# A change to a kernel

A Trainium2 kernel in raw Bass. Each change is traced through the code before it is run; then its result is given, and at the end why.

## The inputs

From the reference program:

~~~python
D_MODEL = 1024
BATCH = 1
SEQ = 256
DEPTH = 2
N_META = 16
N_A_LAYERS = DEPTH // 2
N_B_LAYERS = DEPTH - N_A_LAYERS
POOL_WINDOWS = (2, 4, 8, 16)
POOL_GROUP = D_MODEL // len(POOL_WINDOWS)
SB_HEADS = 16
SB_HEAD_DIM = D_MODEL // SB_HEADS
Q_BLOCK = 128
PEER_HEADS = 8
PEER_N_KEYS = 128
PEER_N_EXPERTS = PEER_N_KEYS * PEER_N_KEYS
PEER_TOPK = 16
PEER_QUERY_DIM = 256
PEER_HALF = PEER_QUERY_DIM // 2
PEER_CHUNK = 16
EPS = 1e-6
DEPTH_2 = 1
MEM_LEN = 256
MOBA_HEADS = 8
MOBA_HEAD_DIM = 64
MOBA_BLOCK = 256
MOBA_TOPK = 3
MOBA_Q_CHUNK = 32
RET_HEADS = 4
RET_QK_DIM = 128
RET_V_DIM = 128
RET_CHUNK = 128
ROPE_BASE = 10000.0
MEM_HEADS = 4
MEM_HEAD_DIM = 128
REL_BUCKETS = 32
REL_MAX_DIST = 2048
D_FF = 2816
CONV_WIDTH = 3
NEG_INF = -1e30
MOBA_W = MOBA_HEADS * MOBA_HEAD_DIM
RET_QK_W = RET_HEADS * RET_QK_DIM
RET_V_W = RET_HEADS * RET_V_DIM
MEM_W = MEM_HEADS * MEM_HEAD_DIM
IN_SPLIT_AT = tuple(int(s) for s in np.cumsum(IN_SIZES)[:-1])
D_IN = int(sum(IN_SIZES))
def setup_inputs(seed=0):
    out = dict(first_inputs(seed))
    for name, value in second_inputs(seed + 1).items():
        if name != "x":
            out[name + "_2"] = value
    return out
def setup_inputs(seed=0):
    import zlib
    import numpy as np
    out = dict(_drawn_inputs(seed))
    spreads = {}
    factors = {'kv_norm': 2.816,
     'k_norm': 5.648,
     'q_norm': 5.212,
     'g_mix_2': 4.879,
     'ret_gn_gain_2': 8.0,
     'g_mem_2': 8.0,
     'g_ffn_2': 14.77,
     'conv_b_2': 15.024,
     'g_final_2': 8.096,
     'rel_bias_2': 3.389}
    for name, (base, spread) in spreads.items():
        noise = np.random.default_rng([zlib.crc32(name.encode()), seed]).standard_normal(out[name].shape)
        drawn = base * np.exp(spread * noise) if base else spread * noise
        out[name] = jnp.asarray(drawn.astype(out[name].dtype))
    for name, factor in factors.items():
        out[name] = (out[name] * factor).astype(out[name].dtype)
    return out
~~~

## The kernel

This version passes the check below. Parts that the changes do not touch are left out, as marked.

~~~python
from contextlib import ExitStack
import numpy as np
import concourse.bass as bass
from concourse import mybir
D = 1024
SEQ = 256
META = 16
LTOK = SEQ + META
DC = D // 128
EPS = 1e-6
NEG = -1e30
EXPERTS = 128 * 128
# ... lines 13 to 17 left out
R = 6
NU = 6
# ... lines 20 to 22 left out
TILES = [(0, 128), (128, 128), (256, META)]
UNITS = [("pool", 2), ("wq", 16), ("keys", 2),
# ... lines 25 to 28 left out
N_UNITS = sum(n for _, n in UNITS)
N_RING = N_UNITS - 6
# ... lines 31 to 33 left out
ORDER = ["pool", "wq"] + FRONT + ["mem_k", "mem_v", "vr", "gr", "va", "qr", "kr", "qa", "ka", "qm",
# ... lines 35 to 38 left out
PLAN_PE = [dict(kv=5, v=7, k=19, q=31, qe=36, kt=38, qt=41, stick=43, o=68, oe=72, f1=76, wq=77, wqe=82, qr=83, sc=85,
                wq2=85, wqe2=90, qr2=91, sc2=93),
           dict(kv=5, v=7, k=12, q=17, qe=22, kt=24, qt=27, stick=29, o=67, oe=71, f1=75, wq=76, wqe=81, qr=82, sc=84,
                wq2=84, wqe2=89, qr2=90, sc2=92)]
PLAN_DVE = [dict(kv=4, xT=6, kd=33, kn=35, qd=38, qn=40, stick=44, o=69, f1=74, topk=87, topk2=107, end=126),
            dict(kv=4, xT=6, kd=18, kn=20, qd=24, qn=26, stick=30, o=68, f1=73, topk=86, topk2=106, end=126)]
PLAN_ACT = [dict(kv=4, v=20, k=32, ks=34, kt=40, q=38, qs=39, qt=42, stick=44, o=69, f1=74, wq=80, wqe=83, sc=86, wq2=88,
                 wqe2=91, sc2=94, topk=87, topk2=107, end=126),
            dict(kv=4, v=13, k=18, ks=19, kt=26, q=24, qs=25, qt=28, stick=30, o=68, f1=73, wq=79, wqe=82, sc=85, wq2=87,
                 wqe2=90, sc2=93, topk=86, topk2=106, end=126)]
# ... lines 49 to 57 stand in the diff
    return (5 * 2 * H * 4 + 6 + 5 * H * 3) / pick_steps(H)
LAG = 2
Y_AT = 3
YR_AT = (4, 5)
# ... lines 62 to 83 left out
def program(nc, xin, metain, units, cols, cst, cs2, poolm, bc_rows, peer_u, peer_v, mem, rel, out):
# ... lines 85 to 93 left out
    with ctx:
# ... lines 95 to 97 left out
        def S(name):
            if name not in sems:
                sems[name] = ctx.enter_context(nc.semaphore(name))
            return sems[name]
        h = sb("h", [128, 3, D])
        hn = sb("hn", [128, 3, D])
        xT = sb("xT", [128, DC, LTOK])
        colc = sb("colc", [128, NCOL])
        cstc = sb("cstc", [128, NCST])
        ss = sb("ss", [128, 32])
        rs = sb("rs", [128, 32])
        zb = sb("zb", [128, 512], bf16)
        bcF = sb("bcF", [128, D])
# ... lines 111 to 120 left out
        A2W = 13840
# ... lines 122 to 126 left out
        wring = sb("wring", [128, R, 1024])
        a1 = sb("a1", [128, A1W])
        ug = a1[:, 0:NU * 1024].rearrange("p (n d) -> p n d", d=1024)
        vg = a1[:, NU * 1024:A1W].rearrange("p (n d) -> p n d", d=1024)
        a2 = sb("a2", [128, A2W])
        late = sb("late", [128, 4096])
# ... lines 133 to 164 left out
        acc = sb("acc", [128, D])
# ... lines 166 to 214 left out
        mrg = [a2[:, 0:1024], spare]
        memx = pw
        up_cv = a2[:, pw_at:pw_at + 1024].rearrange("p (b k t) -> p b k t", b=2, k=2)
        aT = a2[:, pw_at + 1024:pw_at + 1536].rearrange("p (b t) -> p b t", b=2)
        kmT = h[:, 2, :].rearrange("p (j t) -> p j t", t=SEQ)
        vmem = hn[:, 2, :].rearrange("p (t d) -> p t d", t=2)
        keys1 = [h[:, 2, :], hn[:, 2, :]]
        xflat = xT[:, :, :].rearrange("p c t -> p (c t)")
        zs = [[xflat[:, 0:1024], xflat[:, 1024:2048]], [a1[:, 4096 - 1024:4096], a1[:, 11264:12288]],
              [hn[:, 0, :], hn[:, 1, :]]]
        bcL = bcF[:, :]
        ps = ctx.enter_context(nc.psum_tensor("ps", [128, 8, 512], fp32))
# ... lines 227 to 233 left out
        U0, in_dram = {}, []
        for name in ORDER:
            U0[name] = len(in_dram)
            whole, off, n = PARTS[name] if name in PARTS else (name, 0, start_of[name][1])
            in_dram += range(start_of[whole][0] + off, start_of[whole][0] + off + n)
        KEYS0, KEYS1 = start_of["keys"][0], start_of["keysA"][0]
        apart = [k + m for k in (KEYS0, KEYS1, start_of["keysB"][0]) for m in range(2)]
# ... lines 241 to 260 stand in the diff
            AT[tag] = tuple(n_)
            n_ = [a + b for a, b in zip(n_, k)]
        def high(n):
            i = n - SPLIT0
# ... lines 265 to 288 left out
        def _(sp):
            for t, (c0, P) in enumerate(TILES[:2]):
                sp.dma_start(h[:, t, :], xin[c0:c0 + P, :]).then_inc(S("ld_h"), 16)
            sp.dma_start(h[0:META, 2, :], metain).then_inc(S("ld_h"), 16)
            sp.dma_start(poolP.rearrange("p g s t -> p (g s t)"), poolm).then_inc(S("ld_p"), 16)
            sp.dma_start(cstc[:, :], cst).then_inc(S("ld_c"), 16)
            sp.dma_start(colc[:, :], cols).then_inc(S("ld_c"), 16)
            for n in range(N_RING):
                if n == 2:
                    sp.dma_start(bcP, bc_rows[2:3, :].to_broadcast([128, D])).then_inc(S("ld_s"), 16)
                    sp.dma_start(bcF[:, :], bc_rows[0:1, :].to_broadcast([128, D])).then_inc(S("ld_f"), 16)
                    for m in range(2):
                        sp.dma_start(keys0[:, m * 1024:(m + 1) * 1024], units[KEYS0 + m, :, :]).then_inc(S("ld_k"), 16)
                if n == U0["wqA"]:
                    sp.dma_start(early[:, 0:128], cs2[:, CS2["flip"]:CS2["flip"] + 128]).then_inc(S("ld_e"), 16)
                    sp.dma_start(early[:, 128:896], cs2[:, CS2["bucket"]:NCS2]).then_inc(S("ld_e"), 16)
                    sp.dma_start(tsb[0:32, 0:8], rel).then_inc(S("ld_e"), 16)
                if n == SPLIT0 + R + AHEAD:
                    sp.wait_ge(S("w_used"), SPLIT0 + AHEAD)
                    sp.dma_start(late[:, 0:128], cs2[:, 0:128]).then_inc(S("ld_m"), 16)
# ... lines 309 to 322 stand in the diff
                        sp.dma_start(weights(n)[:, 0, :], units[in_dram[n], :, :]).then_inc(S("kept"), 16)
                    continue
                i = ring_no[n]
                if i >= R:
                    sp.wait_ge(S("w_used"), ring_units[i - R] + 1)
                sp.dma_start(wring[:, i % R, :], units[in_dram[n], :, :]).then_inc(S(f"w{i % R}"), 16)
            for t in range(2):
                for a in range(2):
                    sp.wait_ge(S("fin"), 2 * t + a + 1)
                    sp.dma_start(out[t * 128:(t + 1) * 128, half(a)], hn[:, t, half(a)]).then_inc(S("stored"), 16)
            sp.wait_ge(S("stored"), 64)
# ... lines 334 to 346 left out
        def _(g):
            g.memset(zb[:, :], 0.0).then_inc(S("zeroed"), 1)
            g.memset(ss[:, :], 1.0).then_inc(S("zeroed"), 1)
# ... lines 350 to 355 left out
                                     bass.IndirectOffsetOnAxis(ap=eidx[:, t, k:k + 1], axis=0))\
                    .then_inc(S(f"u{n % NU}"), 16)
            def row_v(t, k, n):
                if n >= NV and on_dve(n - NV):
# ... lines 360 to 365 stand in the diff
            for l in range(2):
                for t, base in gathers(l):
                    count = 16 if t == 2 else SLOTS
                    for k in range(count + V_BEHIND):
# ... lines 370 to 376 left out
        def _(pe):
            owed = {}
            def claim(*banks):
                for b in banks:
                    if b in owed:
                        pe.wait_ge(*owed.pop(b))
            def owe(sem, val, *banks):
                for b in banks:
                    owed[b] = (S(sem), val)
            unit_n = [0]
            def unit():
                n = unit_n[0]
                unit_n[0] += 1
                pe.wait_ge(*loaded(n))
                return weights(n)[:, 0, :]
            def used(ins):
                ins.then_inc(S("w_used"), 1)
            def transposes(tag, src, tiles, chunks=DC, tb=6):
                for n, t in enumerate(tiles):
                    P = TILES[t][1]
                    pe.wait_ge(S("x_ready"), AT[tag][2] + n + 1)
# ... lines 398 to 401 left out
                    last.then_inc(S("turned"), 1)
                    owe("turned_out", AT[tag][3] + n + 1, tb, tb + 1)
            def tokens_out(lhs, tiles, chunks, reader, b0=0, first=0, between=None):
                for n, t in enumerate(tiles):
                    claim(b0 + 2 * n, b0 + 2 * n + 1)
                for c in range(chunks):
                    w = unit()
                    for n, t in enumerate(tiles):
# ... lines 410 to 416 left out
                for n, t in enumerate(tiles):
                    owe(reader, first + n + 1, b0 + 2 * n, b0 + 2 * n + 1)
            def cols_out(J, N, reader, banks, first=0, between=None, c0=0, x=xT):
                for j in range(J):
                    w = unit()
                    b = banks[j % len(banks)]
                    claim(b)
# ... lines 424 to 430 left out
            def x_at(c, c0, P):
                return xT[:, c, c0:c0 + P]
            pe.wait_ge(S("zeroed"), 1)
            for _ in range(WARM):
# ... lines 435 to 437 left out
            pe.wait_ge(S("x_ready"), AT["n0"][2] + 3)
            for c in range(DC):
                e = slice(c * 128, (c + 1) * 128)
# ... lines 441 to 457 stand in the diff
                                                    xT[:, 4 * u + 2 * g + c, c0:c0 + P],
                                                    mix_w[u][:, (2 * g + c) * 256:(2 * g + c + 1) * 256],
                                                    start=c == 0, stop=c == 1)
                    if t == 2:
# ... lines 462 to 468 stand in the diff
                    nc.tensor.matmul(ps[0:P, 6 + j, :], zb[:, 0:P], zb[:, :], start=True, stop=False)
            def keep_warm(n, b):
                claim(b)
                for _ in range(n):
                    nc.tensor.matmul(ps[:, b, :], zb[:, 0:128], zb[:, :], start=True, stop=True)
            def turn_half(tag, t, tb, a, ready, done):
                claim(tb + a)
                pe.wait_ge(S("x_ready"), ready)
                for c in range(4):
                    last = nc.tensor.transpose(ps[:, tb + a, c * 128:(c + 1) * 128],
                                               hn[:, t, (4 * a + c) * 128:(4 * a + c + 1) * 128], ident)
                last.then_inc(S("turned"), 1)
                owe("turned_out", AT[tag][3] + done, tb + a)
            def sums_slot(P, k, n, vfill):
# ... lines 483 to 489 left out
                for j in range(2):
                    last = nc.tensor.matmul(ps[0:P, 6 + j, :], diag[:, pe_slots[n] % 4, 0:P],
                                            vg[:, k % NV, j * 512:(j + 1) * 512], start=False,
                                            stop=n == 16 + 4 * SLOTS - 1)
                last.then_inc(S("vsum"), 1)
            def sums_end(t, m):
# ... lines 496 to 498 left out
                for j in range(2):
                    e = slice(j * 512, (j + 1) * 512)
                    last = nc.tensor.matmul(ps[0:P, 6 + j, :], ident[0:P, 0:P],
                                            acc[:, e] if m in (3, 4) else h[0:P, t, e], start=False, stop=True)
# ... lines 503 to 506 left out
            def q_unit(w, j, a, b):
                for c in range(DC):
                    last = nc.tensor.matmul(ps[:, j % 2, a:b], w[:, c * 128:(c + 1) * 128], xT[:, c, a:b],
                                            start=c == 0, stop=c == DC - 1)
                return last
            def head_scores(hd, tiles):
                for t in tiles:
                    c0, P = TILES[t]
                    b, o = ((2, 0), (2, 256), (3, 0))[t]
                    if t != 1:
                        claim(b)
                    for j in (2 * hd, 2 * hd + 1):
                        last = nc.tensor.matmul(ps[0:P, b, o:o + 128], qT0[:, j % 4, c0:c0 + P],
                                                keys0[:, j * 128:(j + 1) * 128], start=True, stop=True)
                        o += 128
                last.then_inc(S("sc0_pe"), 1)
                if 1 in tiles:
                    owe("scB", hd + 1, 2)
                    owe("scM", hd + 1, 3)
            def head_unit(j):
                w = unit()
                claim(j % 2)
                used(q_unit(w, j, 0, LTOK))
                owe("q0_ev", j // 2 + 2, j % 2)
            def f0_turned(tag, t):
# ... lines 532 to 549 stand in the diff
                used(q_unit(w2[j], j, 128, LTOK))
                owe("q0_ev", 2, j)
# ... lines 552 to 562 stand in the diff
            for hd, a in HEAD_AT.items():
                first.to(a)
                head_unit(2 * hd)
                first.to(a + 4)
                head_unit(2 * hd + 1)
                first.to(a + 7)
                pe.wait_ge(S("q0_ev"), hd + 2)
                head_scores(hd, [0, 1, 2])
            first.to(SLOTS + LAG)
            sums_end(0, 1)
            sums_begin(META)
            for k in range(16):
                sums_slot(META, k, m_base + k, 16 * ((m_base + k) // NV + 1))
            sums_end(2, 2)
            def front(i, bg):
# ... lines 578 to 584 left out
                def pair():
# ... lines 586 to 588 left out
                    return weights(n, 2)
                def tok_turned(src, P, sem, val, done, reader, first, b=2):
                    pe.wait_ge(S(sem), val)
                    claim(b, b + 1)
# ... lines 593 to 597 left out
                def query_turned(b):
                    claim(b)
# ... lines 600 to 604 left out
                def query_half(hf, stage, end, turn_at, score_at):
                    for m in range(4):
                        b = 2 * hf + m // 2
                        w = pair()
                        if m % 2 == 0:
                            claim(b)
                        for c in range(DC):
                            last = nc.tensor.matmul(ps[:, b, m % 2 * 256:m % 2 * 256 + 256], xT[:, c, c0:c0 + 128],
                                                    w[:, :, c * 128:(c + 1) * 128], start=c == 0, stop=c == DC - 1)
                        last.then_inc(S("w_used"), 2)
                        if m % 2:
                            owe("q1_raw", 4 * i + b + 1, b)
                        if m == 2:
                            query_turned(2 * hf)
                        at(stage, m + 1, 4, end)
                    at(turn_at)
# ... lines 621 to 627 stand in the diff
                                                keys1[j // 8][:, (j % 8) * 128:(j % 8 + 1) * 128], start=True, stop=True)
                    last.then_inc(S("sc1_pe"), 1)
                    owe("sc1_ev", 2 * i + hf + 1, 2 * hf, 2 * hf + 1)
                hT = lambda t: hn[0:TILES[t][1], t, :]
                at("kv")
                transposes("kv" + X, hT, kvt, tb=2)
                at("v")
                pe.wait_ge(S("turned_out"), AT["kv" + X][3] + len(kvt))
                x_kv = lambda c, c0, P: xT[:, c, (128 if P == META else c0):(128 if P == META else c0) + P]
# ... lines 637 to 641 left out
                for n, t in enumerate(kvt):
# ... lines 643 to 652 left out
                claim(8, 9)
# ... lines 654 to 656 left out
                transposes("f1" + X, hT, [i], tb=2)
                at("wq")
                pe.wait_ge(S("turned_out"), AT["f1" + X][3] + 1)
# ... lines 660 to 663 left out
            def stick(i, tick):
# ... lines 665 to 677 left out
                def after(p):
                    n = 8 * i + p
                    sp_ = st[:, p % 2, 1, 0:nk * 256].rearrange("p (r k n) -> p r k n", r=2, k=nk)
                    pe.wait_ge(S("sp"), n + 1)
# ... lines 682 to 774 left out
            pe.wait_ge(S("turned_out"), AT["nm"][3] + 2)
# ... lines 776 to 808 left out
            def ahead(i, t):
# ... lines 810 to 812 left out
                else:
                    pe.wait_ge(*loaded(n))
# ... lines 815 to 928 left out
            for n in range(12):
# ... lines 930 to 936 left out
                if n in YR_AT:
                    t = YR_AT.index(n)
                    b = 2 + (n + 1) % 2
                    pe.wait_ge(S("x_ready"), AT["yr"][2] + t + 1)
# ... lines 941 to 948 left out
            for t in range(2):
                pe.wait_ge(S("x_ready"), AT["mg"][2] + t + 1)
# ... lines 951 to 969 left out
        def _(act):
            def squares(tag, src, dst, tiles, col):
                for n, t in enumerate(tiles):
                    P = TILES[t][1]
                    nc.scalar.activation(dst(t), src(t), ACT.Square, accum_out=ss[0:P, col + n:col + n + 1])\
                        .then_inc(S("squared"), 1)
            def root(tag, ap):
                act.wait_ge(S("var_ready"), AT[tag][1] + 1)
                nc.scalar.activation(ap, ap, ACT.Sqrt).then_inc(S("std_ready"), 1)
            def hT(t):
                return hn[0:TILES[t][1], t, :]
            def hh(t):
                return h[0:TILES[t][1], t, :]
            def t_out(tag, tiles, dst, scale=1.0, tb=6):
                for n, t in enumerate(tiles):
                    c0, P = TILES[t]
                    act.wait_ge(S("turned"), AT[tag][3] + n + 1)
                    nc.scalar.activation(dst(c0, P), ps2(tb).rearrange("p (c n) -> p c n", n=128)[:, :, 0:P],
                                         ACT.Copy, scale=scale).then_inc(S("turned_out"), 1)
            def tokens_ev(units_done, tiles, dst, sem, func=ACT.Copy, b0=0):
                act.wait_ge(S("w_used"), units_done)
                for n, t in enumerate(tiles):
                    nc.scalar.activation(dst(t), ps2(b0 + 2 * n, TILES[t][1]), func).then_inc(S(sem), 1)
# ... lines 993 to 999 stand in the diff
                act.wait_ge(S("pool_pe"), c + 1)
                nc.scalar.activation(xT[:, c, :], ps[:, c, 0:LTOK], ACT.Copy, scale=gcol("mix0", c))\
                    .then_inc(S("pool_ev"), 1)
# ... lines 1003 to 1006 left out
            def coef(t, k, n):
                c, p = slice(k % 8, k % 8 + 1), pe_slots[n]
                act.wait_ge(S("gelu"), n + 1)
                nc.scalar.activation(cga[:, c], gel[:, c], ACT.Copy, scale=gates[t][:, k:k + 1]).then_inc(S("cga"), 1)
# ... lines 1011 to 1014 left out
                nc.scalar.activation(diag[:, p % 4, 0:W], unit_mat, ACT.Copy, scale=cga[:, c]).then_inc(S("diag_a"), 1)
# ... lines 1016 to 1024 left out
            def x_row(t):
                nc.scalar.activation(ps2(4), hT(t), ACT.Copy).then_inc(S("x_row"), 1)
            def y_out(t, m):
                act.wait_ge(S("y_pe"), m)
                nc.scalar.activation(hh(t), ps2(6, TILES[t][1]), ACT.Copy).then_inc(S("y"), 1)
            def gate_exps(l, t, h0=0):
                q = tk_number(l, t, h0)
                act.wait_ge(S("gx"), q)
                G = gates[t][:, 16 * h0:16 * (h0 + PICKS[q - 1][3])]
                nc.scalar.activation(G, G, ACT.Exp).then_inc(S("ge"), 1)
            def f0_root(tag, t):
                act.wait_ge(S("mix0_h"), t + 1)
                squares(tag, hh, hT, [t], 3 + t)
                root(tag, rs[:, 3 + t:4 + t])
            def f0_out(tag, t):
                t_out(tag, [t], lambda c0, P: xT[:, :, c0:c0 + P])
            def q_out(a, b, hd):
                nc.scalar.activation(qT0[:, 2 * hd % 4:2 * hd % 4 + 2, a:b], ps[:, 0:2, a:b], ACT.Copy)\
                    .then_inc(S("q0_ev"), 1)
            def scores_out(hd, tiles):
                e = slice(256 * hd, 256 * hd + 256)
                for t in tiles:
                    if t == 2:
                        nc.scalar.activation(s_meta[0:META, e], ps[0:META, 3, 0:256], ACT.Copy).then_inc(S("scM"), 1)
                        act.wait_ge(S("scM"), hd + 1)
                        act.dma_start(s_m[hd * META:(hd + 1) * META, :], s_meta[0:META, e]).then_inc(S("md"), 16)
                    else:
# ... lines 1052 to 1068 stand in the diff
            act.wait_ge(S("sc0_pe"), 2)
            scores_out(0, [1, 2])
            def head_q(hd):
                act.wait_ge(S("w_used"), U0["wq"] + 2 * hd + 2)
                q_out(0, LTOK, hd)
# ... lines 1074 to 1085 stand in the diff
            first = beside(a_base, 0, 0)
            todo = [(a + 6, head_q, (hd,)) for hd, a in HEAD_AT.items()]
            todo += [(a + 8, head_s, (hd,)) for hd, a in HEAD_AT.items()]
            for (t, h0), (a, b) in PICK_AT.items():
                H = PICKS[tk_number(0, t, h0) - 1][3]
                todo.append((int(a + (b - a) * gate_share(H)), gate_exps, (0, t, h0)))
# ... lines 1092 to 1100 left out
            def front(i, bg):
# ... lines 1102 to 1122 left out
                act.wait_ge(S("w_used"), U0["k" + X] + 8)
# ... lines 1124 to 1131 left out
                act.wait_ge(S("w_used"), U0["q" + X] + 8)
# ... lines 1133 to 1138 left out
                for n, t in enumerate(kvt):
                    P, k0 = TILES[t][1], (256 if t == 2 else 128 * t)
                    act.wait_ge(S("kt_pe"), 2 * i + n + 1)
                    nc.scalar.activation(kT[:, :, k0:k0 + P], ps2((2, 0)[n]).rearrange("p (c n) -> p c n", n=128)[:, :, 0:P],
                                         ACT.Copy, scale=gcol("knorm")).then_inc(S("k_norm"), 1)
# ... lines 1144 to 1154 left out
                def query_raw(b):
                    act.wait_ge(S("w_used"), U0["wq" + X] + 4 * b + 4)
                    nc.scalar.activation(s_sb1[:, 512 * b:512 * b + 512], ps[:, b, :], ACT.Copy).then_inc(S("q1_raw"), 1)
# ... lines 1158 to 1179 left out
            def stick(i, tick):
# ... lines 1181 to 1188 left out
                def weights(p):
                    n = 8 * i + p
                    w_ = st[:, p % 2, 0, 0:nk * 256]
                    act.wait_ge(S("dd"), n + 1)
                    nc.scalar.activation(w_, w_, ACT.Exp).then_inc(S("w"), 1)
                def out_(p):
                    n = 8 * i + p
                    act.wait_ge(S("o_pe"), n + 1)
                    nc.scalar.activation(oT[:, p, :], ps[:, p % 2, 384:512], ACT.Copy).then_inc(S("o_ev"), 1)
# ... lines 1198 to 1214 left out
            def w_high(n):
                if SPLIT0 <= n < N_RING:
                    act.wait_ge(*loaded(n))
                    if n >= SPLIT0 + AHEAD:
                        act.wait_ge(S("w_used"), n + 1 - (WH if n >= SPLIT0 + AHEAD + WH else AHEAD))
                    nc.scalar.activation(high(n), weights(n)[:, 0, :], ACT.Copy).then_inc(S("w_high"), 1)
            def x_high(tag, t, c0=0, c1=DC, done=1):
                act.wait_ge(S("turned_out"), AT[tag][3] + done)
                nc.scalar.activation(xH[:, c0:c1, t * 128:(t + 1) * 128],
                                     xT[:, c0:c1, t * 128:(t + 1) * 128], ACT.Copy).then_inc(S("x_high"), 1)
            def square_half(src, t, a, col):
                nc.scalar.activation(hn[:, t, half(a)], src, ACT.Square, scale=1.0 / 32,
                                     accum_out=ss[:, (COL2[col] if a else col):(COL2[col] if a else col) + 1])\
                    .then_inc(S("squared"), 1)
            def root_sum(tag, col):
                act.wait_ge(S("var_ready"), AT[tag][1] + 1)
# ... lines 1231 to 1238 left out
            for j in range(4):
                bg.to(SIDE["mem_k"] + 3 * (j + 1))
                act.wait_ge(S("w_used"), U0["mem_k"] + j + 1)
                nc.scalar.activation(kmT[:, j, :], ps[:, j % 2, 0:256], ACT.Copy).then_inc(S("km_ev"), 1)
            bg.to(SIDE["trev"])
            act.wait_ge(S("w_used"), U0["mem_v"] + 4)
            for t in range(2):
                nc.scalar.activation(vmem[:, t, :], ps[:, 2 + t, :], ACT.Copy).then_inc(S("vm_ev"), 1)
# ... lines 1247 to 1259 left out
            nc.scalar.activation(biasT.rearrange("p h y -> p (h y)"), ps[:, 0:4, :].rearrange("p b n -> p (b n)"),
                                 ACT.Copy).then_inc(S("bias"), 1)
# ... lines 1262 to 1273 left out
            def in_v(k, name, b0, sem, func=ACT.Copy):
                act.wait_ge(S("w_used"), U0[name] + 4)
# ... lines 1276 to 1285 left out
            n0 = U0["qr"]
            for j in range(20):
                w_high(n0 + j + 2)
                act.wait_ge(S("w_used"), n0 + j + 1)
                nc.scalar.activation(qkT[:, IN_T[j], :], ps[:, j % 4, 0:256], ACT.Copy).then_inc(S("iT_ev"), 1)
            act.preload_act_table_set("natural_log_exp_and_others")
            def soft_e(n):
# ... lines 1293 to 1300 left out
                for t, (a, b) in enumerate(spans):
                    col = 8 * (n % 2) + t
                    nc.scalar.activation(p_[:, a:b], src[:, a:b], ACT.Exp, bias=nmx[:, col:col + 1], scale=scale,
                                         accum_out=nmx[:, col + 2:col + 3]).then_inc(S("pe_"), 1)
            def soft_tev(n):
# ... lines 1306 to 1310 left out
                nc.scalar.activation(pw[:, n % 2, 512:512 + w_], ps[:, b, 0:w_], ACT.Copy).then_inc(S("pt_ev"), 1)
            def soft_oev(n):
# ... lines 1313 to 1319 left out
                nc.scalar.activation(dst, ps[r, 4 + n % 2, 0:256], ACT.Copy).then_inc(S("y_high"), 1)
            n0 = U0["in_z"]
            soft_e(0)
            for n in range(12):
                w_high(n0 + 2 * n + 2)
                if n == 0:
                    act.wait_ge(S("var_ready"), AT["ry"][1] + 1)
# ... lines 1327 to 1341 left out
                if n % 2:
                    m = n // 2
                    act.wait_ge(S("w_used"), n0 + 4 * m + 4)
# ... lines 1345 to 1348 left out
            n0 = U0["br"]
# ... lines 1350 to 1371 left out
            def a_high(j):
                act.wait_ge(S("a_T"), j + 1)
                nc.scalar.activation(aH[:, j, :], aT[:, j % 2, :], ACT.Copy).then_inc(S("a_high"), 1)
            n0 = U0["up"]
            for j in range(FFC):
                for k in range(2):
                    m = k * FFC + j
                    w_high(n0 + 2 * j + k + 2)
                    act.wait_ge(S("w_used"), n0 + 2 * j + k + 1)
# ... lines 1381 to 1398 left out
        def _(dve):
# ... lines 1400 to 1405 left out
            def hT(t):
                return hn[0:TILES[t][1], t, :]
            def hh(t):
                return h[0:TILES[t][1], t, :]
            def rstd(tag, src, dst, n_wait, width):
                if n_wait:
                    dve.wait_ge(S("squared"), AT[tag][0] + n_wait)
                v.tensor_scalar(dst, src, 1.0 / width, EPS, ALU.mult, ALU.add).then_inc(S("var_ready"), 1)
                dve.wait_ge(S("std_ready"), AT[tag][1] + 1)
                link(v.reciprocal(dst, dst))
            def norm(tag, tiles, col, src=hh, gain=None, dst=hT):
                rstd(tag, ss[:, col:col + len(tiles)], rs[:, col:col + len(tiles)], len(tiles), D)
                for n, t in enumerate(tiles):
# ... lines 1419 to 1422 left out
                    else:
                        i = v.scalar_tensor_tensor(hT(t), src(t), r, gain[0:P, :], ALU.mult, ALU.mult)
                    i.then_inc(S("x_ready"), 1)
            def t_out(tag, tiles, gain, free=None, tb=6, dst=xT):
                if free is not None:
                    dve.wait_ge(S("w_used"), free)
                for n, t in enumerate(tiles):
                    c0, P = TILES[t]
                    dve.wait_ge(S("turned"), AT[tag][3] + n + 1)
                    v.tensor_tensor(dst[:, :, c0:c0 + P], ps2(tb).rearrange("p (c n) -> p c n", n=128)[:, :, 0:P],
                                    gains(gain, P), ALU.mult).then_inc(S("turned_out"), 1)
            def add_h(units_done, sem, tiles):
                dve.wait_ge(S("w_used"), units_done)
                for n, t in enumerate(tiles):
# ... lines 1437 to 1442 stand in the diff
                v.tensor_scalar(firsts[:, a0:a0 + A], cc("iota", 16)[:, a0:a0 + A], float(B), float(at - a0 * B),
# ... lines 1444 to 1451 stand in the diff
            for t in range(3):
                if t < 2:
                    dve.wait_ge(S("mix_pe"), t + 1)
# ... lines 1455 to 1460 stand in the diff
                H = PICKS[q - 1][3]
                e = slice(16 * h0, 16 * (h0 + H))
                e2 = slice(32 * h0, 32 * (h0 + H))
# ... lines 1464 to 1556 left out
            def dot(t, k, n):
# ... lines 1558 to 1562 left out
                v.scalar_tensor_tensor(ug[:, n % NU, :], ug[:, n % NU, :], 1.0, hnm if t == 2 else ps2(4),
                                       ALU.mult, ALU.mult, accum_out=dots[:, k % 8:k % 8 + 1]).then_inc(S("dot"), 1)
            def coef(t, k, n, gate):
# ... lines 1566 to 1569 left out
                if on_dve(n):
# ... lines 1571 to 1578 left out
                    else:
                        old = acc[:, :]
                        dve.wait_ge(S("vdve"), d)
                    v.scalar_tensor_tensor(acc[:, :], vg[:, n % NV, :], cgt[:, c], old, ALU.mult, ALU.add)\
# ... lines 1583 to 1593 left out
                    if k >= 2:
                        coef(t, k - 2, base + k - 2, gates[t][:, k - 2:k - 1])
                return slot
            def flush(t, base, n):
# ... lines 1598 to 1606 stand in the diff
                if t == 2:
                    dve.wait_ge(S("md"), 16 * PEER_H)
                else:
                    dve.wait_ge(S("sc" + "AB"[t]), h0 + PICKS[tk_number(0, t, h0) - 1][3])
                topk(0, t, h0, lambda share: bg.to(a + (b - a) * share))
# ... lines 1612 to 1615 left out
            def front(i, bg):
# ... lines 1617 to 1625 left out
                def heads_scaled(tok, cols, sem):
                    P = tok.shape[0]
                    tok3 = tok.rearrange("p (g e) -> p g e", e=64)
                    v.tensor_tensor(tok3, tok3, hsum[0:P, cols].unsqueeze(2).to_broadcast([P, 16, 64]), ALU.mult)\
                        .then_inc(S(sem), 1)
                if i == 0:
                    dve.wait_ge(S("dot"), 16 + SLOTS)
                    v.memset(kT[:, :, LTOK:384], 0.0)
# ... lines 1634 to 1636 left out
                at("xT")
                dve.wait_ge(S("w_used"), U0["wq"] + 16 if i == 0 else U0["wqA"] + 16)
                for n, t in enumerate(kvt):
                    P = TILES[t][1]
                    c0 = 128 if t == 2 else TILES[t][0]
                    dve.wait_ge(S("turned"), AT["kv" + X][3] + n + 1)
                    src = ps2(2).rearrange("p (c n) -> p c n", n=128)[:, :, 0:P]
                    last = v.tensor_tensor(xT[:, :, c0:c0 + P], src, gains("kvn", P), ALU.mult)
                    if t == i:
                        last = v.tensor_tensor(xTq, src, gains("mix1", P), ALU.mult)
                    last.then_inc(S("turned_out"), 1)
                k_rows = [TILES[t][1] for t in kvt]
                at("kd")
                for n, P in enumerate(k_rows):
# ... lines 1651 to 1654 left out
                for n, P in enumerate(k_rows):
# ... lines 1656 to 1659 left out
                dve.wait_ge(S("q_rstd"), i + 1)
                heads_scaled(kq_tok[2], slice(32, 48), "q_tok")
                at("stick")
                stick(i, lambda p, more=0: bg.to(min(plan["o"], int(plan["stick"] + (plan["o"] - plan["stick"]) * p / 8) + more)))
# ... lines 1664 to 1670 stand in the diff
                    dve.wait_ge(S("sc1_ev"), 2 * i + hf + 1)
                    topk(1, i, 4 * hf, lambda share: at(a, share, 1, b))
                bg.to(SLOTS)
            def stick(i, tick):
                nk = 2 + i
                W = nk * 128
                valid = cc("valid", 384)[:, 384 - W:384].unsqueeze(1).to_broadcast([128, 2, W])
# ... lines 1678 to 1688 left out
                for p in range(8):
# ... lines 1690 to 1692 left out
                    v.scalar_tensor_tensor(t_, z_, 0.0, t_, ALU.max, ALU.add).then_inc(S("sp"), 1)
# ... lines 1694 to 1707 left out
            def w_low(n):
                if SPLIT0 <= n < N_RING:
                    dve.wait_ge(S("w_high"), n - SPLIT0 + 1)
                    v.tensor_tensor(low(n), weights(n)[:, 0, :], high(n), ALU.subtract).then_inc(S("w_low"), 1)
            def x_low(t):
                e = slice(t * 128, (t + 1) * 128)
                dve.wait_ge(S("x_high"), 1)
                v.tensor_tensor(xL[:, :, e], xT[:, :, e], xH[:, :, e], ALU.subtract).then_inc(S("x_low"), 1)
# ... lines 1716 to 1722 left out
            dve.wait_ge(S("turned"), AT["nm"][3] + 2)
# ... lines 1724 to 1736 left out
            def mean_square(tag, col):
                dve.wait_ge(S("squared"), AT[tag][0] + 2)
                v.tensor_tensor(rs[:, col:col + 1], ss[:, col:col + 1], ss[:, COL2[col]:COL2[col] + 1], ALU.add)\
                    .then_inc(S("var_ready"), 1)
            def inverse(tag, col):
                dve.wait_ge(S("std_ready"), AT[tag][1] + 1)
# ... lines 1743 to 1747 left out
            def t_out_half(tag, t, gain, tb, a, done):
                dve.wait_ge(S("turned"), AT[tag][3] + done)
                v.tensor_tensor(xT[:, 4 * a:4 * a + 4, t * 128:(t + 1) * 128],
                                ps[:, tb + a, :].rearrange("p (c n) -> p c n", n=128),
                                gains(gain, 128)[:, 4 * a:4 * a + 4, :], ALU.mult).then_inc(S("turned_out"), 1)
# ... lines 1753 to 1759 left out
            dve.wait_ge(S("squared"), AT["n2B"][0] + 1)
# ... lines 1761 to 1795 left out
            n0 = U0["qr"]
# ... lines 1797 to 1852 left out
            n0 = U0["in_z"]
# ... lines 1854 to 1857 left out
            for n in range(12):
# ... lines 1859 to 1871 left out
                if n == 0:
                    dve.wait_ge(S("std_ready"), AT["ry"][1] + 1)
# ... lines 1874 to 1881 left out
            n0 = U0["br"]
            for k in range(3):
                for c in range(4):
                    w_low(n0 + 4 * k + c + 2)
                for t in range(2):
                    if t == 0:
                        dve.wait_ge(S("t0_pe"), k + 1)
                    else:
                        dve.wait_ge(S("w_used"), n0 + 4 * k + 4)
# ... lines 1891 to 1911 left out
            def add_t(n, sem, t, units_done, b0):
                if t == 0:
                    dve.wait_ge(S("t0_pe"), n)
                else:
                    dve.wait_ge(S("w_used"), units_done)
# ... lines 1917 to 1939 left out
            n0 = U0["up"]
            for j in range(FFC):
                for k in range(2):
                    w_low(n0 + 2 * j + k + 2)
# ... lines 1944 to 1953 left out
                v.tensor_tensor(aT[:, j % 2, :], up_cv[:, j % 2, 0, :], up_cv[:, j % 2, 1, :], ALU.mult)\
                    .then_inc(S("a_T"), 1)
                if j:
                    a_low(j - 1)
# ... lines 1958 to 1964 stand in the diff
                                           ALU.mult, ALU.mult).then_inc(S("fin"), 1)
            add_t(5, "down_h", 0, N_RING, 4)
            mean_square("n4A", 19)
            add_t(5, "down_h", 1, N_RING, 4)
# ... lines 1969 to 1980 left out
def _pack_units(a):
# ... lines 1982 to 1986 left out
    kv, wq = a["w_kv"], a["peer_wq"]
    front = [_n(kv[:, :D]), _n(kv[:, D:]), _n(a["w_q"][0]), _n(a["w_o"][0]), _t(wq[1]), keys[1]]
    parts = [
        a["pool_w"][0].reshape(2, 2, 2, 128, 256).transpose(0, 3, 1, 2, 4).reshape(2, 128, 1024),
        _t(wq[0]), keys[0], *front, *front,
# ... lines 1992 to 2024 left out
    for hd in range(4):
# ... lines 2026 to 2072 left out
~~~

## The check

Each version is built for the chip and then run in the instruction-level simulator with its race detector on. The run must end, and the outputs must be finite and agree with the reference within bounds. A version can fail by a data race, a semaphore race, a deadlock, NaN or inf, wrong values, a read of memory that it has not written, or a refusal by the build. The simulator fills memory that was never written with NaN and refuses most reads of bytes that still belong to an earlier tile. The race detector takes semaphore waits and drains, with what follows from them, as order. Queue order serves between TensorE's matmuls and transposes, except in the row-tile case below; on another engine it does not order a compute instruction's write after an earlier compute instruction's read, whatever the distance. It also counts as data races, when nothing orders them, two engines on one PSUM bank and 32-partition quadrant, reads included; two matmuls from different row tiles of one tiling mode into one bank and quadrant; and two Pool instructions in which different Q7 cores both read or both write the same 16 partitions, the cores being counted from each operand's start partition. A wait on an engine's compute instruction covers its earlier compute instructions. Most reads of SBUF or PSUM bytes last written under another tensor's name are refused, padding included.

## Change 1, to the kernel above

~~~diff
--- before.py
+++ after.py
@@ -49,9 +49,9 @@
 ACT_FROM = 86
 PICKS = [(0, 0, 0, 1), (0, 0, 1, 1), (0, 0, 2, 2), (0, 0, 4, 2), (0, 0, 6, 2), (0, 2, 0, 1), (0, 1, 0, 4), (0, 1, 4, 4),
          (1, 0, 0, 4), (1, 0, 4, 4), (1, 1, 0, 4), (1, 1, 4, 4)]
-PICK_AT = {(0, 2): (10, 22), (0, 4): (28, 40), (0, 6): (46, 58), (2, 0): (58, 66), (1, 0): (66, 92), (1, 4): (92, 118)}
-HEAD_AT = {3: 0, 4: 9, 5: 18, 6: 27, 7: 36}
-WARM = 28
+PICK_AT = {(0, 1): (1, 9), (0, 2): (17, 27), (0, 4): (33, 45), (0, 6): (49, 59), (2, 0): (58, 66), (1, 0): (66, 92), (1, 4): (92, 118)}
+HEAD_AT = {2: 0, 3: 7, 4: 15, 5: 23, 6: 31, 7: 39}
+WARM = 34
 def pick_steps(H):
     return 5 * 2 * H * 4 + 6 + 5 * H * 3 + 8 + 6 * 4 * H
 def gate_share(H):
@@ -241,20 +241,28 @@
         assert sorted(in_dram + apart) == list(range(N_UNITS))
         assert len(in_dram) == N_RING
         KEPT = {U0["wq" + x] + 12 + m: m for x in "AB" for m in range(4)}
-        ring_units = [n for n in range(N_RING) if n not in KEPT]
+        early_at = {U0["pool"] + m: vg[:, m, :] for m in range(2)}
+        early_at.update({U0["wq"] + m: vg[:, 2 + m, :] for m in range(4)})
+        for m, place in enumerate([late[:, 2048:3072], late[:, 3072:4096], acc[:, :], a2[:, A2W - 1024:A2W]]):
+            early_at[U0["wq"] + 10 + m] = place
+        ring_units = [n for n in range(N_RING) if n not in KEPT and n not in early_at]
         ring_no = {n: i for i, n in enumerate(ring_units)}
         assert ring_no[U0["wqA"]] % 2 == ring_no[U0["wqB"]] % 2 == R % 2 == 0
         def weights(n, m=1):
             if n in KEPT:
                 return kept[:, KEPT[n]:KEPT[n] + m, :]
+            if n in early_at:
+                return early_at[n].unsqueeze(1)
             return wring[:, ring_no[n] % R:ring_no[n] % R + m, :]
         def loaded(n):
             if n in KEPT:
                 return S("kept"), 16 * len(set(KEPT.values()))
+            if n in early_at:
+                return (S("ahead0"), 32) if n < U0["wq"] else (S("ahead1"), 64) if n < U0["wq"] + 4 else (S("ahead2"), 64)
             return S(f"w{ring_no[n] % R}"), 16 * (ring_no[n] // R + 1)
         SPLIT0 = U0["vr"]
         AT, n_ = {}, [0, 0, 0, 0]
-        for tag, *k in [("n0", 3, 1, 3, 0), ("f0A", 1, 1, 1, 1), ("f0B", 1, 1, 1, 1), ("f0M", 1, 1, 1, 1),
+        for tag, *k in [("n0", 3, 1, 3, 0), ("f0A", 1, 1, 1, 2), ("f0B", 1, 1, 1, 1), ("f0M", 1, 1, 1, 1),
                         ("kvA", 2, 1, 2, 2), ("f1A", 1, 1, 1, 1), ("kvB", 1, 1, 1, 1), ("f1B", 1, 1, 1, 1), ("nm", 2, 1, 2, 2), ("n2A", 1, 1, 1, 1), ("n2B", 2, 1, 2, 2), ("ry", 0, 1, 0, 0),
                         ("yr", 0, 0, 2, 0), ("mg", 0, 0, 2, 0),
                         ("n3A", 2, 1, 2, 2), ("n3B", 2, 1, 2, 2), ("n4A", 2, 1, 0, 0), ("n4B", 2, 1, 0, 0)]:
@@ -309,14 +317,17 @@
                     sp.dma_start(late[:, 128:2688], cs2[:, CS2["cosq"]:CS2["bucket"]]).then_inc(S("ld_m"), 16)
                     sp.dma_start(bcG, bc_rows[3:4, 0:512].to_broadcast([128, 512])).then_inc(S("ld_m"), 16)
                 if n == U0["in_z"]:
-                    sp.dma_start(bcL, bc_rows[4:5, :].to_broadcast([128, D])).then_inc(S("ld_g"), 16)
+                    sp.dma_start(bcL, bc_rows[4:5, :].to_broadcast([128, D])).then_inc(S("ld_s"), 16)
                 if n == U0["oA"]:
                     sp.wait_ge(S("turned"), AT["kvA"][3] + 2)
                     for m in range(2):
-                        sp.dma_start(keys1[m], units[KEYS1 + m, :, :]).then_inc(S("ld_k1"), 16)
+                        sp.dma_start(keys1[m], units[KEYS1 + m, :, :]).then_inc(S("ld_k"), 16)
                 if n == U0["mem_k"]:
                     sp.wait_ge(S("eidx"), tk_number(1, 1, 4))
                     sp.dma_start(memx[:, :, :], mem.rearrange("(t p) d -> p t d", p=128)).then_inc(S("ld_mem"), 16)
+                if n in early_at:
+                    sp.dma_start(early_at[n], units[in_dram[n], :, :]).then_inc(loaded(n)[0], 16)
+                    continue
                 if n in KEPT:
                     if n < U0["wqB"]:
                         sp.wait_ge(S("sc0_pe"), PEER_H + 1)
@@ -360,6 +371,8 @@
                     g.wait_ge(S("vdve"), dve_slots[n + 1 - NV])
                 elif n >= NV:
                     g.wait_ge(S("vsum"), pe_slots[n + 1 - NV])
+                elif n < 6:
+                    g.wait_ge(S("w_used"), U0["wq"] + max(0, n - 1))
                 g.indirect_dma_start(vg[:, n % NV, :], None, peer_v,
                                      bass.IndirectOffsetOnAxis(ap=eidx[:, t, k:k + 1], axis=0))\
                     .then_inc(S(f"v{n % NV}"), 16)
@@ -441,17 +454,18 @@
                 P_ = poolP[:, c // 2, :, :]
                 nc.tensor.matmul(ps[:, c, 0:LTOK], hn[:, 0, e], P_[:, 0, :], start=True, stop=False)
                 nc.tensor.matmul(ps[:, c, 128:256], hn[:, 1, e], P_[:, 1, 128:256], start=False, stop=False)
-                nc.tensor.matmul(ps[:, c, 256:LTOK], hn[0:META, 2, e], P_[0:META, 2, 256:LTOK], start=False, stop=False)
-                nc.tensor.matmul(ps[:, c, 0:16], hn[0:META, 2, e], P_[0:META, 2, 0:16], start=False, stop=True)\
-                    .then_inc(S("pool_pe"), 1)
+                meta_at = ((c // 2) * 3 + 2) * LTOK
+                meta_cols = a1[0:META, meta_at:meta_at + 512].rearrange("p (a b) -> p a b", b=256)[:, :, 0:META]
+                nc.tensor.matmul(ps[:, c, :].rearrange("p (a b) -> p a b", b=256)[:, :, 0:META], hn[0:META, 2, e],
+                                 meta_cols, start=False, stop=True).then_inc(S("pool_pe"), 1)
                 owe("pool_ev", c + 1, c)
             pe.wait_ge(S("pool_ev"), DC)
             pe.wait_ge(S("pw"), 2)
             mix_w = [unit(), unit()]
-            def mix(t):
+            def mix(t, halves=(0, 1)):
                 c0, P = TILES[t]
-                claim(2 * t, 2 * t + 1)
-                for u in range(2):
+                for u in halves:
+                    claim(2 * t + u)
                     for g in range(2):
                         for c in range(2):
                             last = nc.tensor.matmul(ps[0:P, 2 * t + u, g * 256:(g + 1) * 256],
@@ -462,7 +476,8 @@
                         used(last)
                 if t < 2:
                     last.then_inc(S("mix_pe"), 1)
-                owe("mix0_h", t + 1, 2 * t, 2 * t + 1)
+                if halves[-1] == 1:
+                    owe("mix0_h", t + 1, 2 * t, 2 * t + 1)
             def sums_begin(P):
                 claim(6, 7)
                 for j in range(2):
@@ -532,18 +547,20 @@
                 transposes(tag, lambda t: hn[0:TILES[t][1], t, :], [t])
             mix(0)
             mix(1)
-            f0_turned("f0A", 0)
-            mix(2)
-            pe.wait_ge(S("turned_out"), AT["f0A"][3] + 1)
+            mix(2, (0,))
+            for a in range(2):
+                turn_half("f0A", 0, 6, a, AT["f0A"][2] + 1, 2)
+            mix(2, (1,))
+            pe.wait_ge(S("turned_out"), AT["f0A"][3] + 2)
             w2 = [unit(), unit()]
             claim(0, 1)
             for j in range(2):
                 last = q_unit(w2[j], j, 0, 128)
             last.then_inc(S("q00_pe"), 1)
-            f0_turned("f0B", 1)
             pe.wait_ge(S("q0_ev"), 1)
             pe.wait_ge(S("ld_k"), 32)
             head_scores(0, [0])
+            f0_turned("f0B", 1)
             f0_turned("f0M", 2)
             pe.wait_ge(S("turned_out"), AT["f0M"][3] + 1)
             for j in range(2):
@@ -552,11 +569,10 @@
             pe.wait_ge(S("q0_ev"), 2)
             pe.wait_ge(S("scA"), 1)
             head_scores(0, [1, 2])
-            for hd in (1, 2):
-                head_unit(2 * hd)
-                head_unit(2 * hd + 1)
-                pe.wait_ge(S("q0_ev"), hd + 2)
-                head_scores(hd, [0, 1, 2])
+            head_unit(2)
+            head_unit(3)
+            pe.wait_ge(S("q0_ev"), 3)
+            head_scores(1, [0, 1, 2])
             (_, a_base), (_, m_base), (_, b_base) = gathers(0)
             sums_begin(128)
             first = beside(a_base)
@@ -621,7 +637,7 @@
                     query_turned(2 * hf + 1)
                     at(score_at)
                     pe.wait_ge(S("q1_ev"), 4 * i + 2 * hf + 2)
-                    pe.wait_ge(S("ld_k1"), 32)
+                    pe.wait_ge(S("ld_k"), 64)
                     claim(2 * hf, 2 * hf + 1)
                     for j in range(8 * hf, 8 * hf + 8):
                         last = nc.tensor.matmul(ps[:, j // 4, (j % 4) * 128:(j % 4 + 1) * 128], qT1[:, j, :],
@@ -993,7 +1009,8 @@
             act.preload_act_table_set("sqrt_and_others")
             act.wait_ge(S("ld_h"), 48)
             act.wait_ge(S("zeroed"), 4)
-            squares("n0", hh, hT, [0, 1, 2], 0)
+            squares("n0", hh, hT, [0], 0)
+            squares("n0", hh, hT, [2], 2)
             root("n0", rs[:, 0:3])
             act.wait_ge(S("ld_c"), 32)
             for c in range(DC):
@@ -1052,17 +1069,19 @@
                         nc.scalar.activation(s_sb0[t][:, e], ps[:, 2, 256 * t:256 * t + 256], ACT.Copy)\
                             .then_inc(S("sc" + "AB"[t]), 1)
             f0_root("f0A", 0)
-            f0_out("f0A", 0)
+            act.wait_ge(S("turned"), AT["f0A"][3] + 1)
+            nc.scalar.activation(xT[:, 0:4, 0:128], ps[:, 6, :].rearrange("p (c n) -> p c n", n=128), ACT.Copy)\
+                .then_inc(S("turned_out"), 1)
             f0_root("f0B", 1)
+            f0_root("f0M", 2)
             act.wait_ge(S("q00_pe"), 1)
             q_out(0, 128, 0)
-            f0_out("f0B", 1)
-            f0_root("f0M", 2)
             act.wait_ge(S("sc0_pe"), 1)
             scores_out(0, [0])
+            f0_out("f0B", 1)
             f0_out("f0M", 2)
             act.wait_ge(S("x_ready"), AT["f0M"][2] + 1)
-            act.dma_start(bcF[:, :], bc_rows[1:2, :].to_broadcast([128, D])).then_inc(S("ld_f1"), 16)
+            act.dma_start(bcF[:, :], bc_rows[1:2, :].to_broadcast([128, D])).then_inc(S("ld_f"), 16)
             x_row(0)
             act.wait_ge(S("w_used"), U0["wq"] + 2)
             q_out(128, LTOK, 0)
@@ -1074,12 +1093,9 @@
             def head_s(hd):
                 act.wait_ge(S("sc0_pe"), hd + 2)
                 scores_out(hd, [0, 1, 2])
+            gate_exps(0, 0, 0)
             head_q(1)
             head_s(1)
-            gate_exps(0, 0, 0)
-            head_q(2)
-            head_s(2)
-            gate_exps(0, 0, 1)
             for hd in range(PEER_H):
                 act.dma_start(hnm[hd * META:(hd + 1) * META, :], hn[0:META, 2, :]).then_inc(S("md2"), 16)
             (_, a_base), (_, m_base), (_, b_base) = gathers(0)
@@ -1437,6 +1453,8 @@
                     v.tensor_tensor(hh(t), hh(t), ps2(2 * n, TILES[t][1]), ALU.add).then_inc(S(sem), 1)
             dve.wait_ge(S("zeroed"), 4)
             dve.wait_ge(S("ld_h"), 48)
+            v.scalar_tensor_tensor(hT(1), hh(1), 1.0, hh(1), ALU.mult, ALU.mult, accum_out=ss[:, 1:2])\
+                .then_inc(S("squared"), 1)
             norm("n0", [0, 1, 2], 0)
             dve.wait_ge(S("ld_c"), 32)
             for a0, A, B, at in PAIRS:
@@ -1444,8 +1462,8 @@
                                 ALU.mult, ALU.add)
             dve.wait_ge(S("ld_s"), 16)
             for u in range(2):
-                dve.wait_ge(S(f"w{u}"), 16)
-                w4 = wring[:, u, :].rearrange("p (g c d) -> p g c d", g=2, c=2)
+                dve.wait_ge(*loaded(u))
+                w4 = weights(u)[:, 0, :].rearrange("p (g c d) -> p g c d", g=2, c=2)
                 v.tensor_tensor(w4, w4, bcP[:, 512 * u:512 * u + 512].rearrange("p (g d) -> p g d", g=2)
                                 .unsqueeze(2).to_broadcast([128, 2, 2, 256]), ALU.mult).then_inc(S("pw"), 1)
             dve.wait_ge(S("ld_f"), 16)
@@ -1455,6 +1473,10 @@
                 else:
                     dve.wait_ge(S("w_used"), U0["pool"] + 2)
                 v.tensor_tensor(hh(t), hh(t), ps2(2 * t, TILES[t][1]), ALU.add).then_inc(S("mix0_h"), 1)
+                if t == 1:
+                    dve.wait_ge(S("turned"), AT["f0A"][3] + 2)
+                    v.tensor_copy(xT[:, 4:8, 0:128], ps[:, 7, :].rearrange("p (c n) -> p c n", n=128))\
+                        .then_inc(S("turned_out"), 1)
                 norm("f0" + "ABM"[t], [t], 3 + t, gain=bcF[:, :])
             def topk(l, t, h0=0, tick=lambda share: None):
                 q = tk_number(l, t, h0)
@@ -1598,9 +1620,8 @@
                 for k in (n - 2, n - 1):
                     coef(t, k, base + k, gates[t][:, k:k + 1])
             (_, a_base), (_, m_base), (_, b_base) = gathers(0)
-            for hd in range(2):
-                dve.wait_ge(S("scA"), hd + 1)
-                topk(0, 0, hd)
+            dve.wait_ge(S("scA"), 1)
+            topk(0, 0, 0)
             bg = Beside(straight(0, a_base))
             for (t, h0), (a, b) in PICK_AT.items():
                 bg.to(a)
@@ -1664,7 +1685,7 @@
                 at("f1")
                 dve.wait_ge(S("w_used"), U0["o" + X] + 8)
                 v.tensor_tensor(hh(i), hh(i), ps2(0), ALU.add).then_inc(S("wo_h"), 1)
-                dve.wait_ge(S("ld_f1"), 16)
+                dve.wait_ge(S("ld_f"), 32)
                 norm("f1" + X, [i], 11 + i, gain=bcF[:, :])
                 for hf, (a, b) in enumerate([("topk", "topk2"), ("topk2", "end")]):
                     at(a)
@@ -1958,7 +1979,7 @@
             a_low(FFC - 1)
             for c in range(FFC):
                 w_low(U0["down"] + c + 2)
-            dve.wait_ge(S("ld_g"), 16)
+            dve.wait_ge(S("ld_s"), 32)
             def finish(t):
                 for a in range(2):
                     v.scalar_tensor_tensor(hn[:, t, half(a)], h[:, t, half(a)], rs[:, 19 + t:20 + t], bcL[:, half(a)],
~~~

### Trace

1. Hunks in order.
 - PICK_AT gains (0,1), HEAD_AT gains head 2, WARM becomes 34.
 - early_at puts ten units (pool 0-1, wq 0-3, wq 10-13) in vg 0-5, late[2048:4096], acc and the last 1024 of a2. Semaphores ahead0/1/2 appear, and f0A counts 2 turns.
 - SP: ld_g and ld_k1 merge into ld_s and ld_k, as ACT's ld_f1 does into ld_f. Early loads are issued without waits.
 - Pool queue: v gathers n<6 wait on w_used.
 - PE: one meta pooling matmul replaces two, mix takes halves, f0A turns by halves, f0B moves later, head 2 moves into the slots.
 - ACT: squares for tiles 0 and 2, half of the f0A evacuation, reordering.
 - DVE: square of tile 1, pool weights through weights(u), the other f0A half, one early topk.

2. Early units in vg. Does a gather overwrite an unread unit? U0: pool=0, wq=2. Gathers n=0,1 wait for w_used≥2, which is both pool units after mix(2,(1,)). n=2 waits for 3 (wq0), n=5 waits for 6 (wq3, `head_unit(3)`). `used` fires in unit order and the PE completes in order. None of these PE steps needs a v gather. Slots 0-5 exist, since a1 reaches at least 12288 and NU·1024=6144. Closed by `elif n < 6`.

3. Loading counts. ahead0 gets 2·16=32, ahead1 4·16=64, ahead2 4·16=64, and each wait asks for the full sum, so no partial fill can pass. DVE scales vg 0 and 1 after `dve.wait_ge(*loaded(u))`; the PE waits for pw 2. weights(n) is [128,1,1024], so `[:, 0, :]` is legal.

4. Ring. wq 4-9 take i=0..5 without a wait. wq14 is i=6 and waits for ring_units[0]+1 = 7, wq4 used. Ten units are removed, an even number, so the parity assert and two-unit slices keep their alignment. The n==2 block stands before the early `continue`, so bcP, bcF and keys0 are still loaded.

5. acc, late and a2 tail. wq12 sits in acc until head 6, at slots 31-35. Does DVE accumulate there before that? sums_end takes acc only for m 3 and 4; tile A of layer 0 is m=1 and meta m=2, both on h. Tile B's picks need scB up to 8, after head 7. The cs2 load of late[128:2688] comes only at n==SPLIT0+R+AHEAD, after w_used≥SPLIT0+AHEAD. Other early views of late and of a2's last 1024 stand in left-out lines, so those two cannot be settled from the print.

6. Meta pooling. For c//2=3, meta_at=11·272=2992; columns 2992..3007 and 3248..3263 are rows 0:16 and 256:272 of slot 2, provided poolP starts a1 (that line is left out). The output ps[:,c,:] at 0:16 and 256:272 matches. The first matmul starts over 0:272, so has_written is set and both blocks accumulate. The Trainium skill's PSUM page gives this add where the bit is set.

7. n0 squares. ACT adds two to squared, DVE one; rstd waits for 3. Columns are 0, 1, 2. `v.scalar_tensor_tensor(hT(1), hh(1), 1.0, hh(1)...` has two inputs in one quadrant, and `zeroed` 4 covers the ss memset. DVE's own accumulator is read behind that same squared wait.

8. f0A halves. The PE fills bank 6, then 7, each +1 on turned. ACT reads bank 6 at +1, DVE bank 7 at +2; the PE waits for turned_out +2. Does mix(2,(1,)) clash? It writes bank 5 and reads xT columns 256:272; the halves write columns 0:128, read by mix(0), which precedes turned. f0B's transposes claim 6 and 7 at +2. No bank is shared.

9. Waiting cycle in the start. DVE: add t=0, f0A norm, add t=1, wait turned+2, copy, f0B norm, add t=2, f0M norm. ACT: f0A root, bank 6, f0B root, f0M root, then q00_pe. f0M's root needs mix0_h 3, from DVE after f0B's std_ready, which ACT has already given. DVE needs w_used 2 from mix(2,(1,)), which follows only x_ready f0A. The PE's q0 needs turned_out +2 and mix0_h 1. head_scores(0,[0]) needs q0_ev 1, given before f0_out f0B, and bank 2 by mix0_h 2. ACT's f0B evacuation follows sc0_pe 1, which the PE now gives before f0_turned("f0B"). No cycle. Later writes to banks 0 and 1 columns 128:272 follow q0_ev 1.

10. Merged semaphores. Can a later increment meet an early wait? The second ld_f DMA follows x_ready f0M, after DVE's wait for 16. keys1's ld_k follows turned kvA, after the PE's wait for 32. bcL's ld_s follows ring waits far past the pool weights. All ordered.

11. Slots. ACT takes head_q at 6,13,21,29,37,45 and head_s at 8,15,...,47. Head 3: the PE's unit at 11, ACT's head_q 13, scores 14, head_s 15, DVE's pick (0,2) at 17. The pick at 33 needs head 5 (31), at 49 head 7 (47). Pick (0,1) waits for scA 2, given by head_s(1) before the slots. gate_exps(0,0,0) moved ahead of head_q(1) needs only DVE's first topk, which needs scA 1.

12. Gate slots. H=1: share 61/93, 1+8·0.656 → 6, tying with head_q(2). H=2: 116/172, 17+6.74 → 23, tying with head_s(4). Does a tie break order? Either order is free of a cycle, as the PE's unit at 4 or scores at 22 do not need that gate. Whether todo is sorted by a bare tuple, which would compare functions and raise, lies in lines left out. The (0,6) end at 59 overlaps 58 by one slot and only makes `to(58)` idle.

13. No fault follows from printed lines. The riskiest new access is the v gather into vg 2-5 over wq weights, closed by `g.wait_ge(S("w_used"), U0["wq"] + max(0, n - 1))`. What remains is the unseen early use of late and a2's tail (a race), and the tie in todo (a build error). The forecast is a pass.

Verdict before the run: it passes the check (chance of passing: 73 in 100).

### Result

The version passed the check. It also gave the right result on a Trainium2 chip.

## Why change 1 passed

A near version deadlocked:

~~~text
DeadlockException: Deadlock detected!
simulate(): machine quiescent with 10 timeline(s) still parked — deadlock:
  Core 0: DVE waits for ACT, ACT waits for DVE.
  Core 0: DVE is stuck at I-15723 (Max, kernel.py:1500): scA (Sem152) is 5 and must be >= 6. ACT I-11731 (Activation, kernel.py:1069) would add 1, but comes 5 instructions after I-11723, where ACT is stuck; 2 more instructions would add to it.
  Core 0: ACT is stuck at I-11723 (Activation, kernel.py:1022): dot (Sem136) is 31 and must be >= 32. DVE I-15730 (TensorScalarPtr, kernel.py:1585) would add 1, but comes 5 instructions after I-15723, where DVE is stuck; 496 more instructions would add to it.
[cut]
~~~

From that version to this one:

~~~diff
--- before.py
+++ after.py
@@ -50,6 +50,6 @@
 PICKS = [(0, 0, 0, 1), (0, 0, 1, 1), (0, 0, 2, 2), (0, 0, 4, 2), (0, 0, 6, 2), (0, 2, 0, 1), (0, 1, 0, 4), (0, 1, 4, 4),
          (1, 0, 0, 4), (1, 0, 4, 4), (1, 1, 0, 4), (1, 1, 4, 4)]
-PICK_AT = {(0, 1): (1, 9), (0, 2): (15, 26), (0, 4): (31, 43), (0, 6): (47, 58), (2, 0): (58, 66), (1, 0): (66, 92), (1, 4): (92, 118)}
-HEAD_AT = {2: 0, 3: 7, 4: 16, 5: 24, 6: 32, 7: 40}
+PICK_AT = {(0, 1): (1, 9), (0, 2): (17, 27), (0, 4): (33, 45), (0, 6): (49, 59), (2, 0): (58, 66), (1, 0): (66, 92), (1, 4): (92, 118)}
+HEAD_AT = {2: 0, 3: 7, 4: 15, 5: 23, 6: 31, 7: 39}
 WARM = 34
 def pick_steps(H):
~~~

The riskiest point is the slot at which DVE starts a pick against the slot at which ACT delivers its scores. For t = 0, DVE's `topk(0, t, h0, ...)` waits for `scA` at h0 + H. ACT supplies it in `head_s`, queued at `(a + 8, head_s, (hd,))`. ACT's slot work needs DVE's dots, so a pick must not start before its last head's slot a + 8.

Here `HEAD_AT = {2: 0, 3: 7, 4: 15, 5: 23, 6: 31, 7: 39}` puts heads 3, 5 and 7 at 15, 31 and 47, and the picks start at 17, 33 and 49: two slots spare each.

The near version had head 5 at 24, so its scores came at 32, while pick (0, 4) began at 31. The message fits: DVE parks with `scA` 5 of 6, and ACT parks with `dot` 31 of 32, five instructions short of the copy that adds to `scA`. The thirty-second dot lies behind the parked pick. Its pick (0, 6) at 47 against head 7 at 48 has the same fault (not run, as the first stop hides it). Its pick (0, 2) at 15 against head 3 at 15 was passed, since `scA` had reached 5.

The rule comes from the code's waits and the message; the body of `to` is left out.

The trace in hindsight. Step 11 decided it: it lists ACT's `head_s` slots 15, 31 and 47 and compares picks 33 and 49 with 31 and 47, the exact comparison that the near version failed. 

Step 13 names the v gathers as the riskiest access; that is closed by its quoted wait, though the near run broke on the slots instead.

Steps 5, 6, 7 and 12 rested partly on left-out lines: the views of `late` and a2, where poolP starts, the other `zeroed` increments, and how `todo` is ordered. The pass settles that the tie at slots 6 and 23 raises no build error and that the detector found no race in this run over the two early places.

To carry over. When picks and the heads that feed them are moved along one slot schedule, compare for every pick its start slot with the slot at which the other engine delivers the last score it waits for, since that engine may itself need the parked engine's next slot.
